# A change to a kernel

A Trainium2 kernel in raw Bass. Each change is traced through the code before it is run; then its result is given, and at the end why.

## The inputs

From the reference program:

~~~python
D_MODEL = 1024
BATCH = 1
SEQ = 512
DEPTH = 2
CHUNK = 64
RMS_EPS = 1e-6
DN_WIDTH = D_MODEL // 2
DN_DHEAD = 128
DN_HEADS = DN_WIDTH // DN_DHEAD
DN_CONV = 4
SA_WIDTH = D_MODEL // 4
SA_DHEAD = 64
SA_HEADS = SA_WIDTH // SA_DHEAD
SA_DKV = SA_DHEAD
IDX_HEADS = 4
IDX_DHEAD = 64
IDX_TOPK_MAX = 256
Q_BLOCK = 128
HG_WIDTH = D_MODEL // 4
HG_DHEAD = 64
HG_HEADS = HG_WIDTH // HG_DHEAD
D_MIX = DN_WIDTH + SA_WIDTH + HG_WIDTH
D_FF = 2816
FFN_CONV = 3
SPLIT_SIZES = (DN_WIDTH, DN_WIDTH, DN_WIDTH, DN_WIDTH, DN_HEADS, DN_HEADS,
               SA_WIDTH, SA_DKV, SA_DKV, IDX_HEADS * IDX_DHEAD, IDX_DHEAD, IDX_HEADS,
               HG_WIDTH, HG_WIDTH, HG_WIDTH, HG_WIDTH)
D_IN = sum(SPLIT_SIZES)
SPLIT_POINTS = tuple(int(p) for p in np.cumsum(SPLIT_SIZES)[:-1])
HEAD_DIM = 64
LRU_WIDTH = D_MODEL // 2
LRU_BLOCKS = LRU_WIDTH // HEAD_DIM
SB_HEADS = D_MODEL // 256
FOX_HEADS = D_MODEL // 256
SB_WIDTH = SB_HEADS * HEAD_DIM
CONV_WIDTH = 4
LRU_C = 8.0
def setup_inputs(seed=0):
    out = dict(first_inputs(seed))
    for name, value in second_inputs(seed + 1).items():
        if name != "x":
            out[name + "_2"] = value
    return out
def setup_inputs(seed=0):
    import zlib
    import numpy as np
    out = dict(_drawn_inputs(seed))
    spreads = {}
    factors = {'hg_lb': 7.337,
     'hg_norm': 2.996,
     'b_fgate_2': 34.216,
     'conv_b_2': 2.889,
     'b_rgate_2': 57.214,
     'b_igate_2': 32.888,
     'g_qk_2': 3.513}
    for name, (base, spread) in spreads.items():
        noise = np.random.default_rng([zlib.crc32(name.encode()), seed]).standard_normal(out[name].shape)
        drawn = base * np.exp(spread * noise) if base else spread * noise
        out[name] = __import__('jax').numpy.asarray(drawn.astype(out[name].dtype))
    for name, factor in factors.items():
        out[name] = (out[name] * factor).astype(out[name].dtype)
    return out
~~~

## The kernel

This version passes the check below. Parts that the changes do not touch are left out, as marked.

~~~python
from contextlib import ExitStack, contextmanager
import concourse.bass as bass
from concourse import mybir
F32 = mybir.dt.float32
F32R = mybir.dt.float32r
I32 = mybir.dt.int32
ALU = mybir.AluOpType
ACT = mybir.ActivationFunctionType
AX = mybir.AxisListType.X
P = 128
T = 512
NT = T // P
D = 1024
KD = D // P
DEPTH = 2
C = 64
NC = T // C
F = 2816
NF = F // P
# ... lines 20 to 26 left out
BESIDE = 4
# ... lines 28 to 43 left out
ADA_W = 384
# ... lines 45 to 74 left out
B_TAP, B_DNC, B_DNN, B_HGN, B_LB = 0, 2 * NF, 2 * NF + 48, 2 * NF + 49, 2 * NF + 50
# ... lines 76 to 79 left out
        self.sem = ctx.enter_context(nc.semaphore(name))
# ... lines 81 to 84 left out
    def next(self, eng, n=1):
        at = self.seen.setdefault(id(eng), [0, 0])
        at[1] += n
        eng.wait_ge(self.sem, at[0] + at[1])
# ... lines 89 to 114 left out
def program(nc, a, out):
    ctx = ExitStack()
    with ctx:
# ... lines 118 to 121 left out
        ps = ctx.enter_context(nc.psum_tensor("ps", [P, 8, 512], F32))
# ... lines 123 to 127 left out
        sq = sb("sq", P, 4, T)
        std = sb("std", P, T)
        rstd = sb("rstd", P, T)
        ident = sb("ident", P, P)
        stair = sb("stair", P, 63)
        ones = sb("ones", P, 512)
# ... lines 134 to 143 left out
        epsc = sb("epsc", P, 1)
# ... lines 145 to 258 left out
        FACTORS = (0, 7, 5, 6)
# ... lines 260 to 332 left out
        sq_ready = ev("sq_ready")
        sq_used = ev("sq_used")
        std_done = ev("std_done")
        rec_done = ev("rec_done")
# ... lines 337 to 412 left out
        nr_done = ev("nr_done")
        nr_std = ev("nr_std")
        nr_cast = ev("nr_cast")
# ... lines 416 to 464 left out
        def _(sp):
# ... lines 466 to 468 left out
            def slot(halves, i=None):
# ... lines 470 to 579 left out
            sp.dma_start(out_rows[:, 0:2, HALF:D], result[:, 0:2, HALF:D]).then_inc(out_done.sem, 16)
            sp.wait_ge(out_act.sem, 2)
            sp.dma_start(out_rows[:, 2:4, HALF:D], result[:, 2:4, HALF:D]).then_inc(out_done.sem, 16)
            sp.wait_ge(out_done.sem, 48)
        @block.gpsimd
        def _(g):
# ... lines 586 to 627 left out
            def conditioning(src, col):
                for n in range(NA * KD):
# ... lines 630 to 633 left out
                    at_ = n // KD * ADA_W
# ... lines 635 to 702 left out
        def _(s):
            link = Order(s, act_order)
            n_sq = [0]
            n_norm = [0]
# ... lines 707 to 714 left out
            def split(i=None, whole=False, first=None):
# ... lines 716 to 720 left out
                if first:
                    first()
# ... lines 723 to 726 left out
            def raw(dst, b, tiles_behind):
                at_ = mm_done.seen[id(s)]
                s.wait_ge(mm_done.sem, at_[0] + at_[1] - tiles_behind)
                s.activation(dst, ps[:, b, :], ACT.Copy).then_inc(v_raw.sem, 1)
                s.drain().then_inc(mm_free.sem, 1)
            def parts(shift=None):
                for k in range(KD):
                    h_sum.next(s)
                    if shift is None:
                        s.activation(hh[:, k, :], sq[:, k % 4, :], ACT.Copy).then_inc(h_hi.sem, 1)
                    else:
                        s.activation(hh[:, k, :], sq[:, k % 4, :], ACT.Identity, bias=shift(k))\
# ... lines 739 to 746 left out
            def square(src):
                if n_sq[0] >= 4:
                    s.wait_ge(sq_used.sem, n_sq[0] - 3)
                s.activation(sq[:, n_sq[0] % 4, :], src, ACT.Square).then_inc(sq_ready.sem, 1)
                n_sq[0] += 1
            def norm(srcs, n, before=None, rows=False):
# ... lines 753 to 756 left out
                s.wait_ge(sq_used.sem, n_sq[0])
                if n_norm[0]:
                    s.wait_ge(rec_done.sem, n_norm[0])
                n_norm[0] += 1
                R, N = (NT * len(srcs), P) if rows else (P, T)
                s.activation(std[0:R, 0:N], ps[0:R, 7, 0:N], ACT.Sqrt, bias=epsc[0:R, 0:1], scale=1.0 / n)\
                    .then_inc(std_done.sem, 1)
            def sum_square(k, src):
                if k == 0:
                    s.wait_ge(sq_used.sem, n_sq[0])
                if k >= 4:
                    s.wait_ge(sq_used.sem, n_sq[0] + k - 3)
                s.activation(sq[:, sum_slot(k), :], src, ACT.Square).then_inc(sq_ready.sem, 1)
                if k == KD - 1:
                    n_sq[0] += KD
            def wide_norm(srcs, before=None, summed=False):
                for k, src in enumerate(srcs):
                    if before:
                        before(k)
                    if summed:
                        sum_square(k, src)
# ... lines 778 to 784 stand in the diff
                link(s.activation(std[0:N, 0:cols], ps[0:N, b, 0:cols], ACT.Ln, bias=epsc[0:N, 0:1], scale=1.0 / n))
                s.activation(rstd[0:N, 0:cols], std[0:N, 0:cols], ACT.Exp, scale=-0.5).then_inc(nr_done.sem, 1)
            def softmax(lgb, prb, mxb, smb, pTb, beside=None):
                def exp(i):
# ... lines 789 to 792 left out
                    s.activation(prb[:, i % 4, 0:K], lgb[:, i % 4, 0:K], ACT.Exp, scale=-1.0,
                                 bias=mxb[:, i % 4:i % 4 + 1], accum_out=smb[:, i % 4, 0:1])\
# ... lines 795 to 809 left out
            def up_weight(i, j, h):
                at_ = P + B_TAP + h * NF + j
                return par[:, :, :].rearrange("p a b -> p (a b)")[:, bass.ds(i * 2 + at_, 1)]
            def ffn(func, conv_first, after=None):
                s.preload_act_table(func)
                def tap(i, j, h):
                    if conv_first:
                        act_ready.ring(s, 2) if h == 0 else None
                        s.activation(conv[:, h, j, :], ps[:, 2 * j + h, :], ACT.Copy, scale=up_weight(i, j, h))\
# ... lines 819 to 826 left out
                def pairs(i, turn, last=False):
                    for j in range(2):
                        split(turn, first=lambda: tap(i, j, 0), whole=last and j == 1)
                        gate(j)
                        split(turn, first=lambda: tap(i, j, 1), whole=last and j == 1)
# ... lines 832 to 845 left out
            def gates_softplus(dst, tmp, bias):
# ... lines 847 to 850 left out
            for n in range(NT):
                if n % 2 == 0:
                    s.wait_ge(x_loaded[n // 2].sem, 16)
                link(s.activation(hT[:, 2 * n:2 * n + 2, :].rearrange("p a b -> p (a b)"), xs[:, n, :], ACT.Square,
                                  accum_out=std[:, n:n + 1]))
            s.activation(std[:, NT:2 * NT], std[:, 0:NT], ACT.Sqrt, bias=epsc[:, 0:1], scale=1.0 / D)\
                .then_inc(nr_std.sem, 1)
            for l in range(DEPTH):
# ... lines 859 to 870 left out
                for n in range(2):
                    split(first=lambda: s.activation(cbuf[:, 1 - n, :], ps[:, n, :], ACT.Copy)
# ... lines 873 to 881 left out
                def tap(j):
                    if j >= 2:
                        s.wait_ge(silu_done.sem, j - 1)
                    s.activation(cbuf[:, j % 2, :], ps[:, j % 4, :], ACT.Copy,
                                 scale=par[:, 1, B_DNC + 36 + j:B_DNC + 37 + j]).then_inc(conv_tap.sem, 1)
# ... lines 887 to 890 left out
                def keep(j):
                    if j < 20:
                        s.activation(kept[j - 12], ps[:, j % 4, :], ACT.Silu).then_inc(mm_free.sem, 1)
                    else:
                        if j == 20:
                            s.wait_ge(ix_used.sem, 3)
                        s.activation(hk_in[j - 20], ps[:, j % 4, :], ACT.Sigmoid, scale=-1.0)
                        s.activation(hs[j - 20], ps[:, j % 4, :], ACT.Sigmoid)
                        s.drain().then_inc(mm_free.sem, 1)
                for j in range(22):
                    if j == 12:
                        silu(11)
                    split(first=lambda: tap(j) if j < 12 else keep(j))
# ... lines 904 to 912 left out
                        s.activation(cact[:, :], cs[:, :], ACT.Silu).then_inc(c_act.sem, 1)
                s.drain().then_inc(silu_done.sem, 1)
                g_in.next(s)
# ... lines 916 to 922 stand in the diff
                raw(cbuf[:, 0, :], 2, 1)
                link(s.activation(head[:, 3:4], head[:, 0:1], ACT.Exp))
                if not l:
# ... lines 926 to 928 left out
                link(s.activation(gtmp[0:4, :], gtmp[0:4, :], ACT.Exp, scale=-1.0))
                s.activation(gtmp[0:4, :], gtmp[0:4, :], ACT.Ln, bias=1.0).then_inc(g_soft.sem, 1)
                raw(cbuf[:, 1, :], 3, 0)
                def rates(i):
                    if 10 <= i < 12:
                        q = i - 10
                        s.activation(hs[q], hs[q], ACT.Ln, scale=lb[:, 1, q:q + 1], bias=lb[:, 2, q:q + 1])\
                            .then_inc(hg_b.sem, 1)
                softmax(lg, pr, mx, sm, pT, rates)
                for q in range(2):
                    s.activation(hk[q], hk_in[q], ACT.Copy, scale=lb[:, 1, q:q + 1]).then_inc(act_order.sem, 1)
# ... lines 940 to 942 left out
                def decay(m):
# ... lines 944 to 947 left out
                    s.activation(he[m % 2], he[m % 2], ACT.Exp, scale=-1.0).then_inc(hg_exp.sem, 1)
                def parted(m):
# ... lines 950 to 958 left out
                    for h in range(2):
                        s.activation(dst[:, :, h, :], src.rearrange("p (n c) -> p n c", c=c), ACT.Copy,
                                     scale=bdones[:, 64 * h:64 * h + 1]).then_inc(hg_ke.sem, 1)
# ... lines 962 to 1014 left out
                def deviation(N, cols, n):
                    s.wait_ge(sq_used.sem, n_sq[0])
                    s.wait_ge(rec_done.sem, n_norm[0])
                    n_norm[0] += 1
                    s.activation(std[0:N, 0:cols], ps[0:N, 7, 0:cols], ACT.Sqrt, bias=epsc[0:N, 0:1], scale=1.0 / n)\
                        .then_inc(std_done.sem, 1)
                for h in HEADS:
                    square(oraw[:, h, :])
                split()
# ... lines 1024 to 1030 stand in the diff
                for k in range(4):
                    if k == 2:
                        for q in range(2):
                            hg_oc.next(s)
# ... lines 1035 to 1037 left out
                deviation(P, 16, C)
# ... lines 1039 to 1053 left out
            for l in range(DEPTH):
# ... lines 1055 to 1064 left out
                def down_square(d):
                    if d == 1:
                        link(s.activation(hgw[:, 0:4], par[:, 1, B2_LAM:B2_LAM + 4], ACT.Abs))
                        s.activation(hgw[:, 4:8], hgw[:, 0:4], ACT.Exp, scale=-1.0).then_inc(g_abs.sem, 1)
# ... lines 1069 to 1079 left out
                def gate(j):
                    lr_gates.next(s)
                    s.activation(lr_t[j], ps[:, 5, :], ACT.Sigmoid, bias=par[:, 1, B2_BR + j:B2_BR + j + 1])\
                        .then_inc(act_order.sem, 1)
                    s.activation(lr_i[j], ps[:, 6, :], ACT.Sigmoid, bias=par[:, 1, B2_BI + j:B2_BI + j + 1])\
# ... lines 1085 to 1087 left out
                    s.activation(lr_t[j], lr_t[j], ACT.Tanh, scale=hgw[:, 12 + j:13 + j]).then_inc(lr_tanh.sem, 1)
                for n in range(3, 21):
# ... lines 1090 to 1092 left out
                    if n == 4:
# ... lines 1094 to 1096 left out
                        s.activation(ftmp[0:4, :], ftmp[0:4, :], ACT.Ln, bias=1.0).then_inc(ff_ln.sem, 1)
# ... lines 1098 to 1104 left out
                    if n == 17:
                        for j in range(4):
                            lr_rec.next(s)
                            s.activation(lr_t[j], lr_t[j], ACT.Sqrt).then_inc(lr_root.sem, 1)
# ... lines 1109 to 1115 left out
                def soft(h):
                    def first(b):
# ... lines 1118 to 1180 left out
            for n in (2, 3):
                s.wait_ge(out_tr.sem, NT + n + 1)
                s.activation(result[:, n, HALF:D], ps[:, 4 + n, :], ACT.Copy).then_inc(out_act.sem, 1)
        @block.tensor
        def _(pe):
# ... lines 1186 to 1188 left out
            n_sq = [0]
            n_norm = [0]
# ... lines 1191 to 1243 left out
            first = [None, None]
            def first_out(lo, half, ks, begin=False):
                if begin:
                    first[half] = parts_ready(True), bank()
                w, b = first[half]
# ... lines 1249 to 1260 left out
            def turn_raw(b, src):
                v_raw.next(pe)
                for n in range(NT):
                    m = pe.transpose(ps[:, b, n * P:(n + 1) * P], src[:, n * P:(n + 1) * P], ident[:])
                m.then_inc(v_turn.sem, 1)
            def norm_part(k, n, lhsT=None):
                sq_ready.next(pe)
                if k == 0 and n_norm[0]:
                    pe.wait_ge(std_done.sem, n_norm[0])
                pe.matmul(ps[:, 7, :], ones[:, 0:P] if lhsT is None else lhsT, sq[:, n_sq[0] % 4, :],
                          start=k == 0, stop=k == n - 1).then_inc(sq_used.sem, 1)
                n_sq[0] += 1
                if k == n - 1:
                    n_norm[0] += 1
            def norm(n, lhsT=None):
                for k in range(n):
# ... lines 1277 to 1293 stand in the diff
                pe.wait_ge(rec_done.sem, n_norm[0])
                for m in range(first, last):
# ... lines 1296 to 1303 stand in the diff
                    t, h = i // 4, i % 4
                    K, b = (t + 1) * P, LOGITS[i % 3]
                    if i >= 3:
# ... lines 1307 to 1309 left out
                def turned(i):
# ... lines 1311 to 1314 left out
                    for kt in range(i // 4 + 1):
                        m = pe.transpose(ps[:, TURNED[i % 2], kt * P:(kt + 1) * P],
                                         prb[:, i % 4, kt * P:(kt + 1) * P], ident[:])
# ... lines 1318 to 1337 left out
            def row_part(b, k, n):
                sq_ready.next(pe)
                if k == 0 and n_norm[0]:
                    pe.wait_ge(std_done.sem, n_norm[0])
                for t in range(NT):
                    m = pe.matmul(ps[0:NT, b, 0:P], stair[:, 31 - t:31 - t + NT],
                                  sq[:, n_sq[0] % 4, t * P:(t + 1) * P],
                                  start=k == 0 and t == 0, stop=k == n - 1 and t == NT - 1)
                m.then_inc(sq_used.sem, 1)
                n_sq[0] += 1
            def total_parts(b):
# ... lines 1349 to 1371 stand in the diff
                    m = pe.matmul(ps[:, b, t * P:(t + 1) * P], ident[:, t:t + 1].broadcast_to([P, P]),
                                  rstd[:, 0:P], start=True, stop=True)
                m.then_inc(nr_cast.sem, 1)
            def conditioned(n):
                ada_step.next(pe, KD)
                for j in range(AJ):
                    m = pe.matmul(ps[:, 5, bass.ds(n * AJ + j, 1)], ada_out[:, j * P:(j + 1) * P], ones[:, 0:1],
                                  start=True, stop=True)
                m.then_inc(ada_used.sem, 1)
            def out_part(ks):
                for n in range(NT):
                    for k in ks:
                        m = pe.transpose(ps[:, 4 + n, k % 4 * P:(k % 4 + 1) * P], xT[:, k, n * P:(n + 1) * P], ident[:])
                    if ks[-1] % 4 == 3:
                        m.then_inc(out_tr.sem, 1)
            def ffn(ada=False, squares=True, last=False):
# ... lines 1388 to 1399 left out
                for n in range(NF):
                    w = parts_ready()
                    for j in range(KD):
# ... lines 1403 to 1407 left out
                        at_ = slice(k * T, (k + 1) * T)
                        first = pe.matmul(ps[:, b, :], wh[:, w, j, :], ah[:, at_], start=k == 0, stop=False)
                        if j == 0 and n:
                            first.then_inc(mm_done.sem, 1)
                        pe.matmul(ps[:, b, :], wh[:, w, j, :], al[:, at_], start=False, stop=False)
                        m = pe.matmul(ps[:, b, :], wl[:, w, j, :], ah[:, at_], start=False, stop=k == NF - 1)
# ... lines 1414 to 1435 left out
            pe.transpose(ps[:, 4, 0:P], prow[:, 0, 0, 0, :], ident[:]).then_inc(pt_done.sem, 1)
            for n in range(NT):
# ... lines 1438 to 1440 left out
                    pe.wait_ge(xt_copied.sem, 2 * (n - 1))
                for o in range(2):
                    for k in range(4):
# ... lines 1444 to 1454 stand in the diff
                begin(l * (SLOTS_1 // 2), 2)
                enter(l)
                all_free()
# ... lines 1458 to 1466 left out
                for b, n_ in ((4, 0), (5, 1)):
                    for n in range(NT):
                        pe.transpose(ps[:, b, n * P:(n + 1) * P], cbuf[:, n_, n * P:(n + 1) * P], ident[:])
                pe.matmul(ps[0:4, 6, :], ident[:, 100:104], cbuf[:, 1, :], start=True, stop=True).then_inc(s_turn.sem, 1)
# ... lines 1471 to 1480 left out
                for n in range(22):
# ... lines 1482 to 1488 left out
                    if n == 6 and not l:
                        pe.wait_ge(ix_relu.sem, 12)
                        pe.wait_ge(p_loaded[2].sem, 16 * PARAM_LOADS[2])
                        for m in range(2, 8):
                            i = pe.transpose(ps[:, 4 + m // 4, m % 4 * P:(m % 4 + 1) * P],
                                             prow[:, m // 4, (m // 2) % 2, m % 2, :], ident[:])
                        i.then_inc(pt_done.sem, 1)
# ... lines 1496 to 1502 stand in the diff
                place[1] += 16
                turn_raw(BESIDE, cbuf[:, 0, :])
                pe.wait_ge(mm_free.sem, mm_free.seen[id(pe)][0] + mm_free.seen[id(pe)][1] + 2)
                def beside(i):
                    m = i // 2
                    if i % 2 and m < 8:
                        if m == 0:
                            pe.wait_ge(v_copied.sem, 1)
                            pe.wait_ge(rec_done.sem, n_norm[0])
                        else:
                            pe.wait_ge(bc_used.sem, m)
                        for t in range(NT):
                            j = NT * m + t
                            x = pe.matmul(ps[:, BESIDE, t * P:(t + 1) * P], ident[:, j:j + 1].broadcast_to([P, P]),
                                          rstd[:, 0:P], start=True, stop=True)
                        x.then_inc(bc_done.sem, 1)
                    if i == 2:
                        turn_raw(2, cbuf[:, 1, :])
                    if i == 4:
                        pe.wait_ge(v_copied.sem, 2)
                    if i == 17:
                        g_cum.next(pe)
                        pe.wait_ge(bc_used.sem, 8)
                        for n in range(NT):
                            for o, src in enumerate((gg, bet)):
                                at_ = 8 * n + 4 * o
                                x = pe.matmul(ps[:, BESIDE, at_:at_ + 4], src[0:4, n * P:(n + 1) * P],
                                              ident[0:4, 0:4], start=True, stop=True)
# ... lines 1531 to 1543 left out
                def turn(b, src):
                    for n in range(NT):
                        m = pe.transpose(ps[:, b, n * P:(n + 1) * P], src(n), ident[:])
# ... lines 1547 to 1549 left out
                def scores(b, j, i):
                    for c in range(NC):
                        n, r, at_ = c // 2, C * (c % 2), slice(c * C, (c + 1) * C)
                        m = pe.matmul(ps[r:r + C, b, n * C:(n + 1) * C], dnT[:, j, at_], dnT[:, i, at_],
# ... lines 1554 to 1565 left out
                def blocks(b, p, x, y):
                    for r, h, n, at_ in chunks(p):
                        m = pe.matmul(ps[r, b, at_], x[r, h, n, :], y[r, h, n, :], start=True, stop=True)
# ... lines 1569 to 1589 left out
                pe.transpose(ps[:, ring("LB"), 0:P], level[:, 5, :], ident[:]).then_inc(dn_p.sem, 1)
# ... lines 1591 to 1620 left out
                for h in range(5):
# ... lines 1622 to 1633 left out
                    if h in (2, 4):
                        bs = [ring("W", h // 2 - 1, e) for e in range(2)]
                        for k in range(2 * NC):
                            e, n, hh_ = k % 2, k // 2 % NT, k // NC
                            r, at_ = slice(C * e, C * e + C), slice((NT * hh_ + n) * C, (NT * hh_ + n + 1) * C)
# ... lines 1639 to 1644 left out
                for c in range(NC):
# ... lines 1646 to 1661 left out
                    if c == NC - 1:
                        for q in range(2):
                            hg_kd.next(pe)
                            for n_ in range(NT):
                                i = pe.transpose(ps[:, TURNS[q], n_ * P:(n_ + 1) * P],
                                                 hkd[:, q, n_ * P:(n_ + 1) * P], ident[:])
# ... lines 1668 to 1699 left out
                        i = pe.matmul(ps[ro:ro + 64, STATES[c % 2], n * P + q * 64:n * P + q * 64 + 64],
                                      kdT[r:r + 64, q, n * P + ro:n * P + ro + 64],
                                      hgi[r:r + 64, n, h * 64:h * 64 + 64], start=True, stop=True)
                i.then_inc(hg_ds.sem, 1)
# ... lines 1704 to 1710 stand in the diff
                inter(0)
                inter(1)
                pe.wait_ge(rec_done.sem, n_norm[0])
# ... lines 1714 to 1721 stand in the diff
                    for n in range(NT):
                        c = 8 * q + 2 * n
                        i = pe.matmul(ps[:, 7, c:c + 2], sq[:, n_sq[0] % 4, n * P:(n + 1) * P], bdones[:, 0:P:64],
                                      start=True, stop=True)
                    i.then_inc(sq_used.sem, 1)
                    n_sq[0] += 1
                def cast(q):
                    for n in range(NT):
                        for e in range(2):
                            c = 8 * q + 2 * n + e
                            i = pe.matmul(ps[64 * e:64 * e + 64, HG_FACTOR[q], n * P:(n + 1) * P],
                                          rstd[:, c:c + 1].broadcast_to([P, 64]), ident[:], start=True, stop=True)
# ... lines 1734 to 1742 left out
                n_norm[0] += 1
                first_out(ol[0], 1, (4, 5, 0, 1), True)
                pe.wait_ge(rec_done.sem, n_norm[0])
# ... lines 1746 to 1755 left out
            for l in range(DEPTH):
# ... lines 1757 to 1762 left out
                def column_sums(m):
                    sq_ready.next(pe)
                    if m == 0:
                        pe.wait_ge(std_done.sem, n_norm[0])
                    for t in range(NT):
                        c = 8 * m + 2 * t
                        i = pe.matmul(ps[:, 7, c:c + 2], sq[:, n_sq[0] % 4, t * P:(t + 1) * P], bdones[:, 0:P:64],
                                      start=True, stop=True)
                    i.then_inc(sq_used.sem, 1)
                    n_sq[0] += 1
                def column_cast(m):
                    if m == 0:
                        nr_done.next(pe)
                    for t in range(NT):
                        for e in range(2):
                            c = 8 * m + 2 * t + e
                            i = pe.matmul(ps[64 * e:64 * e + 64, FX_CAST[m], t * P:(t + 1) * P],
                                          rstd[:, c:c + 1].broadcast_to([P, 64]), ident[:], start=True, stop=True)
                    i.then_inc(nr_cast.sem, 1)
# ... lines 1782 to 1817 left out
                def scores(h):
# ... lines 1819 to 1825 left out
                    for b in range(NT):
                        N = T - b * P
# ... lines 1828 to 1866 left out
                def beside(i):
                    if i == 2:
                        row_cast(4)
                    if i == 8:
                        pe.wait_ge(o_set.sem, 4)
                        row_sums(4, 2)
                    if i == 11:
                        row_cast(4)
# ... lines 1875 to 1885 left out
                row_cast(4)
# ... lines 1887 to 1895 left out
        def _(v):
# ... lines 1897 to 1910 left out
            n_sq = [0]
# ... lines 1912 to 1927 left out
                return (n_mm[0] - 1) % 4
            def root():
                v.drain()
# ... lines 1931 to 1939 stand in the diff
                return ps[:, 1 + m % 3, :]
            def sum_add(k):
                v.wait_ge(sq_ready.sem, n_sq[0] + k + 1)
                if k > 1:
                    v.wait_ge(sq_used.sem, n_sq[0] + k - 1)
# ... lines 1945 to 1962 stand in the diff
                        i = v.tensor_tensor(hl[:, k, :], sq[:, k % 4, :], hh[:, k, :].bitcast(F32), ALU.subtract)
                    else:
                        i = v.scalar_tensor_tensor(hl[:, k, :], sq[:, k % 4, :], shift(k), hh[:, k, :].bitcast(F32),
                                                   ALU.add, ALU.subtract)
                    i.then_inc(h_ready.sem, 1)
                for k in range(KD + 1):
                    if k < KD:
                        v.scalar_tensor_tensor(sq[:, k % 4, :], xT[:, k, :], g(k), ps[:, 6, :], ALU.mult, ALU.mult)\
                            .then_inc(h_sum.sem, 1)
                    if k:
                        low(k - 1)
                v.drain()
            def post_norm(y, g, splits=0):
                wide_root(splits)
# ... lines 1977 to 1990 left out
            def taps(dst, b, w, n, bias=None):
                if bias is None:
                    link(v.tensor_scalar(dst, ps[:, b, :], w(n - 1), None, ALU.mult))
                else:
                    link(v.tensor_scalar(dst, ps[:, b, :], w(n - 1), bias, ALU.mult, ALU.add))
# ... lines 1996 to 2003 left out
            def softmax(lgb, prb, mxb, smb, mask, dst, beside=None):
# ... lines 2005 to 2012 left out
                def scale(i):
                    K = (i // 4 + 1) * P
                    at_exp.next(v)
                    link(v.reciprocal(smb[:, i % 4, 1:2], smb[:, i % 4, 0:1]))
# ... lines 2017 to 2156 left out
            def bounds():
                v.wait_ge(c_act.sem, 2)
                link(v.tensor_tensor(hgw[:, 12:14], hgw[:, 8:10], hgw[:, 10:12], ALU.add))
                link(v.reciprocal(hgw[:, 12:14], hgw[:, 12:14]))
# ... lines 2161 to 2168 left out
            for l in range(DEPTH):
                begin(2)
                enter(l)
                def block_1_gain(k):
                    return par[:, 0, A_G + k:A_G + k + 1]
                if l:
                    v.tensor_copy(par[:, :, :], pall[:, 0, l, :, :])
                    v.tensor_copy(head[:, 0:3], tiny[:, l, 0:3])
                    lower_bounds(l)
# ... lines 2178 to 2184 stand in the diff
                    v.tensor_copy(par[:, 1, :], pall[:, 0, 0, 1, :])
                    v.tensor_copy(head[:, 0:3], tiny[:, 0, 0:3])
                    v.drain().then_inc(par_ready.sem, 1)
                    v.sem_inc(pt_copied.sem, 1)
# ... lines 2189 to 2261 left out
                n_mm[0] += 12
                v.wait_ge(silu_done.sem, 13)
                def turned(b, dst):
# ... lines 2265 to 2271 stand in the diff
                    if i == 1:
                        g_soft.next(v)
                        link(v.tensor_scalar(head[:, 3:4], head[:, 3:4], -1.0, None, ALU.mult))
# ... lines 2275 to 2283 left out
                    if i % 2 == 0 and 2 <= i < 18:
                        j = i // 2 - 1
                        bc_done.next(v)
                        v.scalar_tensor_tensor(dnT[:, j, :], dnT[:, j, :], P ** -0.5 if j < 4 else 1.0,
                                               ps[:, BESIDE, :], ALU.mult, ALU.mult).then_inc(bc_used.sem, 1)
# ... lines 2289 to 2291 left out
                    if i == 18:
                        g_turn.next(v)
                        v.tensor_copy(gcol[:, :, :], ps[:, BESIDE, 0:32].rearrange("p (n c) -> p n c", n=NT))\
# ... lines 2295 to 2300 left out
                def exponent(m):
# ... lines 2302 to 2307 left out
                    v.tensor_tensor(he[m % 2].rearrange("p (n c) -> p n c", c=2 * L), src,
                                    src[:, :, L - 1:L].broadcast_to([P, T // (2 * L), 2 * L]), ALU.subtract)\
# ... lines 2310 to 2318 left out
                def selected(m):
# ... lines 2320 to 2322 left out
                    if m < HG_ITEMS:
# ... lines 2324 to 2327 left out
                        v.copy_predicated(dst[:, :, :, 1, :], mask.bitcast(I32).broadcast_to([P, 8, 64 // L, L]),
# ... lines 2329 to 2412 left out
                for h in range(5):
                    if h < 4:
                        src = four(made("KT", h))
                        v.tensor_tensor(kd[:, h, :, :], src, kdc[:, h, :, None].broadcast_to([P, NT, P]), ALU.mult)
                        v.tensor_tensor(kb[:, h, :, :], src, begcol[:, :, h:h + 1].broadcast_to([P, NT, P]), ALU.mult)
                        v.drain().then_inc(dn_v.sem, 1)
                        v.tensor_tensor(vb[:, h, :, :], four(made("VT", h)),
                                        gcol[:, :, 4 + h:5 + h].broadcast_to([P, NT, P]), ALU.mult)\
# ... lines 2421 to 2432 left out
                for c in range(NC):
# ... lines 2434 to 2451 left out
                    if c == 5:
                        for q in range(2):
                            v.tensor_tensor(hkd[:, q, :].rearrange("p (n c) -> p n c", c=C),
                                            chunk_end(hb[q]).broadcast_to([P, NC, C]),
# ... lines 2456 to 2470 left out
                for c in range(1, NC):
                    for q in range(2):
                        at_ = ((c - 1) // 2) * P + q * 64
                        i = v.scalar_tensor_tensor(hS[:, c, q, :], hS[:, c - 1, q, :], hgl[:, q, c - 1:c],
                                                   ps[:, STATES[(c - 1) % 2], at_:at_ + 64], ALU.mult, ALU.add)
                    if c < NC - 1:
# ... lines 2477 to 2483 stand in the diff
                                           ps[:, FACTORS[h], :], ALU.mult, ALU.mult).then_inc(bc_used.sem, 1)
                    v.wait_ge(bc_used.sem, 9 + h)
                    v.tensor_tensor(oT[:, h, :], oraw[:, h, :], zT[:, h, :], ALU.mult).then_inc(o_set.sem, 1)
# ... lines 2487 to 2497 left out
                std_done.next(v)
                v.reciprocal(rstd[:, 0:16], std[:, 0:16]).then_inc(rec_done.sem, 1)
                rec_done.next(v)
# ... lines 2501 to 2507 left out
                n_sq[0] += 22 if l else 14
# ... lines 2509 to 2517 left out
                pre_norm(lambda k: par[:, 0, A_G + 16 + k:A_G + 17 + k])
                n_sq[0] += KD
# ... lines 2520 to 2526 left out
            for l in range(DEPTH):
# ... lines 2528 to 2552 left out
                def columns(j):
# ... lines 2554 to 2582 left out
                def recurrence():
                    for j in range(4):
# ... lines 2585 to 2587 left out
                        v.reciprocal(lr_a[j], lr_a[j]).then_inc(lr_rec.sem, 1)
# ... lines 2589 to 2671 left out
                def raw(h, b):
                    N = T - b * P
# ... lines 2674 to 2678 left out
                def least(m):
                    N = T - m % NT * P
# ... lines 2681 to 2766 left out
                ffn(columns(1), lambda d, src: gated(src, 2, d).then_inc(x_ready.sem, 1), ada=l + 1 < DEPTH,
                    squares=l + 1 < DEPTH, last=l + 1 == DEPTH)
            for n in range(2):
                v.wait_ge(out_tr.sem, NT + n + 1)
                v.tensor_copy(result[:, n, HALF:D], ps[:, 4 + n, :]).then_inc(out_cp.sem, 1)
# ... lines 2772 to 2790 left out
~~~

## The check

Each version is built for the chip and then run in the instruction-level simulator with its race detector on. The run must end, and the outputs must be finite and agree with the reference within bounds. A version can fail by a data race, a semaphore race, a deadlock, NaN or inf, wrong values, a read of memory that it has not written, or a refusal by the build. The simulator fills memory that was never written with NaN and refuses most reads of bytes that still belong to an earlier tile.

## Change 1, to the kernel above

~~~diff
--- before.py
+++ after.py
@@ -778,7 +778,7 @@
                     else:
                         square(src)
                 s.wait_ge(sq_used.sem, n_sq[0])
-                s.activation(std[0:NT, 0:P], ps[0:NT, 7, 0:P], ACT.Sqrt, bias=epsc[0:NT, 0:1], scale=1.0 / D)\
+                s.activation(std[:, 0:NT], ps[:, 7, 0:NT], ACT.Sqrt, bias=epsc[:, 0:1], scale=1.0 / D)\
                     .then_inc(nr_std.sem, 1)
             def row_root(b, N, cols, n):
                 s.wait_ge(sq_used.sem, n_sq[0])
@@ -916,7 +916,7 @@
                 s.activation(bet[0:4, :], bet[0:4, :], ACT.Sigmoid).then_inc(act_order.sem, 1)
                 act_order.next(s)
                 s.wait_ge(sq_used.sem, n_sq[0])
-                s.activation(std[0:32, 0:P], ps[0:32, 7, 0:P], ACT.Sqrt, bias=epsc[0:32, 0:1])\
+                s.activation(std[:, 0:8 * NT], ps[:, 7, 0:8 * NT], ACT.Sqrt, bias=epsc[:, 0:1])\
                     .then_inc(std_done.sem, 1)
                 n_norm[0] += 1
                 s.preload_act_table_set("natural_log_exp_and_others")
@@ -1024,7 +1024,7 @@
                 s.wait_ge(at_out.sem, 16)
                 for k in (4, 5):
                     high_part(oT, k)
-                deviation(4 * NT, P, P)
+                deviation(P, 4 * NT, P)
                 for q in range(2):
                     hg_o.next(s)
                     s.activation(ho[:, q, :], ps[:, HG_INTER[q], :], ACT.Copy).then_inc(hg_c.sem, 1)
@@ -1277,17 +1277,16 @@
                     norm_part(k, n, lhsT)
             def row_norms(n):
                 for m in range(n):
-                    stair_part(m, n)
+                    column_part(m)
                 n_norm[0] += 1
-            def stair_part(m, n):
-                R = NT * n
+            def column_part(m):
                 sq_ready.next(pe)
                 if m == 0 and n_norm[0]:
                     pe.wait_ge(std_done.sem, n_norm[0])
                 for t in range(NT):
                     j = NT * m + t
-                    i = pe.matmul(ps[0:R, 7, 0:P], stair[:, 31 - j:31 - j + R],
-                                  sq[:, n_sq[0] % 4, t * P:(t + 1) * P], start=j == 0, stop=j == R - 1)
+                    i = pe.matmul(ps[:, 7, j:j + 1], sq[:, n_sq[0] % 4, t * P:(t + 1) * P], ones[:, 0:1],
+                                  start=True, stop=True)
                 i.then_inc(sq_used.sem, 1)
                 n_sq[0] += 1
             def row_casts(first, last):
@@ -1296,8 +1295,8 @@
                     bc_used.ring(pe, 3)
                     for t in range(NT):
                         j = NT * m + t
-                        i = pe.matmul(ps[:, 1 + m % 3, t * P:(t + 1) * P], ident[:, j:j + 1].broadcast_to([P, P]),
-                                      rstd[:, 0:P], start=True, stop=True)
+                        i = pe.matmul(ps[:, 1 + m % 3, t * P:(t + 1) * P], rstd[:, j:j + 1].broadcast_to([P, P]),
+                                      ident[:], start=True, stop=True)
                     i.then_inc(bc_done.sem, 1)
             def attention(q, k, v, second=False, beside=None):
                 def logits(i):
@@ -1349,23 +1348,40 @@
                 pe.wait_ge(sq_used.sem, n_sq[0] + KD - 2)
                 if n_norm[0]:
                     pe.wait_ge(std_done.sem, n_norm[0])
+                pe.matmul(ps[:, b, 0:NT], ident[:], stair[:, 0:NT], start=True, stop=False)
                 for j, slot in enumerate((0, sum_slot(KD - 1))):
                     if j:
                         sq_ready.next(pe, KD)
                     for t in range(NT):
-                        m = pe.matmul(ps[0:NT, b, 0:P], stair[:, 31 - t:31 - t + NT], sq[:, slot, t * P:(t + 1) * P],
-                                      start=j == 0 and t == 0, stop=j == 1 and t == NT - 1)
+                        m = pe.matmul(ps[:, b, t:t + 1], sq[:, slot, t * P:(t + 1) * P], ones[:, 0:1],
+                                      start=False, stop=j == 1 and t == NT - 1)
                     m.then_inc(sq_used.sem, 1)
                 n_sq[0] += KD
             def summed_norm():
                 total_parts(7)
-                row_cast(6)
+                wide_cast()
             def row_sums(b, n):
                 for k in range(n):
                     row_part(b, k, n)
             def wide_norm():
-                row_sums(7, KD)
-                row_cast(6)
+                for k in range(KD):
+                    sq_ready.next(pe)
+                    if k == 0:
+                        if n_norm[0]:
+                            pe.wait_ge(std_done.sem, n_norm[0])
+                        pe.matmul(ps[:, 7, 0:NT], ident[:], stair[:, 0:NT], start=True, stop=False)
+                    for t in range(NT):
+                        m = pe.matmul(ps[:, 7, t:t + 1], sq[:, n_sq[0] % 4, t * P:(t + 1) * P], ones[:, 0:1],
+                                      start=False, stop=k == KD - 1 and t == NT - 1)
+                    m.then_inc(sq_used.sem, 1)
+                    n_sq[0] += 1
+                wide_cast()
+            def wide_cast():
+                nr_done.next(pe)
+                for n in range(NT):
+                    m = pe.matmul(ps[:, 6, n * P:(n + 1) * P], rstd[:, n:n + 1].broadcast_to([P, P]), ident[:],
+                                  start=True, stop=True)
+                m.then_inc(nr_cast.sem, 1)
             def row_cast(b):
                 nr_done.next(pe)
                 for t in range(NT):
@@ -1444,11 +1460,7 @@
                         m = pe.transpose(ps[:, 2 * (n % 2) + o, k * P:(k + 1) * P],
                                          xs[:, n, (4 * o + k) * P:(4 * o + k + 1) * P], ident[:])
                     m.then_inc(xt_done.sem, 1)
-            nr_done.next(pe)
-            for n in range(NT):
-                m = pe.matmul(ps[:, 6, n * P:(n + 1) * P], rstd[:, n:n + 1].broadcast_to([P, P]), ident[:],
-                              start=True, stop=True)
-            m.then_inc(nr_cast.sem, 1)
+            wide_cast()
             pe.wait_ge(p_loaded[1].sem, 16 * PARAM_LOADS[1])
             pe.transpose(ps[:, 5, 0:P], prow[:, 0, 0, 1, :], ident[:]).then_inc(pt_done.sem, 1)
             for l in range(DEPTH):
@@ -1496,7 +1508,7 @@
                     if 9 <= n < 17:
                         if n == 9:
                             pe.wait_ge(ix_relu.sem, 12)
-                        stair_part(n - 9, 8)
+                        column_part(n - 9)
                 n_norm[0] += 1
                 tile(True)
                 tile(True)
@@ -1704,7 +1716,7 @@
                 intra(0)
                 intra(1)
                 for h in HEADS:
-                    stair_part(h, 4)
+                    column_part(h)
                 n_norm[0] += 1
                 hg_s.next(pe)
                 hg_qd.next(pe, 2)
@@ -1714,8 +1726,8 @@
                 for h in HEADS:
                     for t in range(NT):
                         j = NT * h + t
-                        i = pe.matmul(ps[:, FACTORS[h], t * P:(t + 1) * P], ident[:, j:j + 1].broadcast_to([P, P]),
-                                      rstd[:, 0:P], start=True, stop=True)
+                        i = pe.matmul(ps[:, FACTORS[h], t * P:(t + 1) * P], rstd[:, j:j + 1].broadcast_to([P, P]),
+                                      ident[:], start=True, stop=True)
                     i.then_inc(bc_done.sem, 1)
                 def sums(q):
                     sq_ready.next(pe)
@@ -1931,9 +1943,9 @@
                 std_done.next(v)
                 v.reciprocal(rstd[:, :], std[:, :]).then_inc(rec_done.sem, 1)
                 rec_done.next(v)
-            def row_roots(n):
+            def column_roots(n):
                 std_done.next(v)
-                v.reciprocal(rstd[0:NT * n, 0:P], std[0:NT * n, 0:P]).then_inc(rec_done.sem, 1)
+                v.reciprocal(rstd[:, 0:NT * n], std[:, 0:NT * n]).then_inc(rec_done.sem, 1)
                 rec_done.next(v)
             def factors(m):
                 bc_done.next(v)
@@ -1945,18 +1957,16 @@
                 v.tensor_tensor(sq[:, 0, :], sq[:, 0, :], sq[:, sum_slot(k), :], ALU.add).then_inc(sq_used.sem, 1)
                 if k == KD - 2:
                     n_sq[0] += KD
-            def wide_root(splits=0, columns=False):
+            def wide_root(splits=0, first=False):
                 v.drain()
                 nr_std.next(v)
-                if columns:
-                    v.reciprocal(rstd[:, 0:NT], std[:, NT:2 * NT]).then_inc(nr_done.sem, 1)
-                else:
-                    v.reciprocal(rstd[0:NT, 0:P], std[0:NT, 0:P]).then_inc(nr_done.sem, 1)
+                at_ = NT if first else 0
+                v.reciprocal(rstd[:, 0:NT], std[:, at_:at_ + NT]).then_inc(nr_done.sem, 1)
                 for n in range(splits):
                     split()
                 nr_cast.next(v)
-            def pre_norm(g, shift=None, splits=0, columns=False):
-                wide_root(splits, columns)
+            def pre_norm(g, shift=None, splits=0, first=False):
+                wide_root(splits, first)
                 def low(k):
                     h_hi.next(v)
                     if shift is None:
@@ -2178,7 +2188,7 @@
                     v.drain().then_inc(par_ready.sem, 1)
                     pre_norm(block_1_gain)
                 else:
-                    pre_norm(block_1_gain, splits=2, columns=True)
+                    pre_norm(block_1_gain, splits=2, first=True)
                     v.wait_ge(const_ready.sem, 2)
                     v.wait_ge(pt_done.sem, 2)
                     link(v.tensor_copy(pall[:, 0, 0, 1, :], ps[:, 5, 0:P]))
@@ -2265,7 +2275,7 @@
                     v_turn.next(v)
                     v.tensor_copy(dst, ps[:, b, :].rearrange("p (n c) -> p n c", n=NT)).then_inc(v_copied.sem, 1)
                 pick(4)
-                row_roots(8)
+                column_roots(8)
                 pick(4)
                 turned(BESIDE, hgi[:, :, 0:P])
                 def beside(i):
@@ -2477,7 +2487,7 @@
                         link(i)
                     else:
                         i.then_inc(hg_s.sem, 1)
-                row_roots(4)
+                column_roots(4)
                 def normed(h):
                     bc_done.next(v)
                     v.scalar_tensor_tensor(oraw[:, h, :], oraw[:, h, :], par[:, 1, B_DNN:B_DNN + 1],
~~~

### Trace

1. Hunks in diff order.
 - ACT `wide_norm`: Sqrt now takes `ps[:, 7, 0:NT]` to `std[:, 0:NT]`; `nr_std` unchanged.
 - ACT block 1 q/k norm: `ps[:, 7, 0:8 * NT]` to `std[:, 0:32]`; `std_done`.
 - ACT `deviation(P, 4 * NT, P)`: `std[:, 0:16]`.
 - PE `stair_part` becomes `column_part`: one-column matmuls into bank 7, column j.
 - PE `row_casts`: operands swapped.
 - PE `total_parts`, `wide_norm`, new `wide_cast`: a zero seed from `stair[:, 0:NT]`, then accumulation into columns 0..3; cast into bank 6.
 - PE prologue calls `wide_cast()`.
 - PE tile loop: `column_part(n - 9)` for n = 9..16.
 - PE delta head norm: `column_part(h)`, and the `FACTORS` cast swapped.
 - DVE: `row_roots` becomes `column_roots`; `wide_root` and `pre_norm` take `first`; callers updated.

2. Algebra of one column. `pe.matmul(ps[:, 7, j:j + 1], sq[:, slot, t * P:(t + 1) * P], ones[:, 0:1], ...)` computes lhsT.T @ rhs, so partition p gets the sum over 128 channels of sq for token t*128+p. With m=0 columns 0..3 are written, m=3 gives 12..15, m=7 gives 28..31. Every matmul has `start=True`. That clears bits over bank 7 but not data, per the Trainium skill's PSUM page, and nothing accumulates here, so earlier columns survive. Counts of `sq_used` stay one per m.

3. Does the accumulated form in `wide_norm` keep its sums? The seed `pe.matmul(ps[:, 7, 0:NT], ident[:], stair[:, 0:NT], start=True, stop=False)` uses stair columns 0..3. The old window `stair[:, 31 - j:31 - j + R]` of `stair_part`, with R = 32 and j up to 31, must have its ones at column 31 to select row j, so columns 0..3 are zeros. The seed writes zeros and sets the bits of columns 0..3 in all quadrants. For k=0, t=0, `start=False` adds; k=4 and k=7 also add. No later `first_mm` hits bank 7 inside the group. Only column 3 gets a `stop`; that flag has no effect on the chip. The seed comes after the `std_done` wait at k=0, and bank 7's next reader waits on `sq_used`. The sums hold.

4. `total_parts`: the seed follows the `sq_used` and `std_done` waits, then slots 0 and `sum_slot(KD - 1)` are added, two `sq_used` increments as before. The left-out lines do not show whether another caller passes a bank other than 7; the printed one is `total_parts(7)`, paired with `wide_cast()`.

5. ACT and DVE for the wide norm. ACT writes `std[:, 0:NT]`; DVE reads `std[:, at_:at_ + NT]` with at_=0, and writes `rstd[:, 0:NT]`. For the first norm the prologue writes `std[:, NT:2 * NT]` and `first=True` gives at_=4. `wide_cast` uses `rstd[:, n:n + 1].broadcast_to([P, P])` as lhsT and `ident[:]` as rhs: out[p, c] = sum_k rstd[k, n]*ident[k, c] = rstd[c, n]. That is the factor of token n*128+c on every partition. Correct, and the same form the prologue had.

6. Delta output norm. `column_part(h)` for four heads gives columns 0..15; `deviation(P, 4 * NT, P)` covers `std[:, 0:16]`; `column_roots(4)` covers `rstd[:, 0:16]`; the cast uses `rstd[:, j:j + 1]` with j = NT*h+t, up to 15. Producer and consumer agree, after `pe.wait_ge(rec_done.sem, n_norm[0])`.

7. Block 1 q/k norm, producers. n=9 gives m=0, n=16 gives m=7, columns 0..31. ACT takes the root of `ps[:, 7, 0:8 * NT]`; `column_roots(8)` leaves `rstd[:, 0:32]`. So rstd[p, j] with j = 4*m+t is the factor for item m, token t*128+p. Who casts these out? Not the `FACTORS` loop, which belongs to step 6. DVE consumes them in `v.scalar_tensor_tensor(dnT[:, j, :], dnT[:, j, :], ..., ps[:, BESIDE, :], ...)` after `bc_done.next(v)`, for even i from 2 to 16.

8. Bank `BESIDE` is filled by the PE function `beside(i)` passed beside attention. Its printed text is `x = pe.matmul(ps[:, BESIDE, t * P:(t + 1) * P], ident[:, j:j + 1].broadcast_to([P, P]), rstd[:, 0:P], start=True, stop=True)`. Was it altered by a hunk? The neighbouring hunk at old line 1496 ends at `tile(True)`, and no other hunk covers the loop. It keeps the row layout: out[p, c] = rstd[j, c].

9. By hand. i=1, m=0, t=0, j=0: the output is rstd[0, c] for c=0..127. In columns 0..31 that is the factor of items 0..7 at tokens 0, 128, 256, 384, spread over tokens 0..31; columns 32..127 were not written by this norm at all. i=7, m=3, t=2, j=14: rstd[14, c], again 32 unrelated factors and 96 old values. i=15, m=7, t=3, j=31: rstd[31, c], likewise. The wanted value was rstd[c, j]. Every normalised q and k in `dnT` gets a wrong factor.

10. Could the 96 columns be never-written bytes, holding NaN instead? Before the change the same matmul contracted all 128 partitions of `rstd[:, 0:P]` after a root that wrote only rows 0..31. NaN in rows 32..127 would have poisoned it, since 0*NaN is NaN. So those rows were finite in the passing version. The filling line is left out; if it covers whole rows of all partitions, rows 0..31 are finite too. A finite outcome is the likelier one, with NaN or an overflow in the delta-rule inverse as residual risk.

11. Synchronisation of that stale cast: `rec_done` at `n_norm[0]`, `bc_used`, `bc_done` are unchanged, so no wait breaks and nothing hangs. `rstd` is still read after its reciprocal.

12. Remaining place: ACT `norm(..., rows)` still names `std[0:R, 0:P]`, which no longer fits `row_norms`. Whether any left-out line calls that pair is not shown, and both printed `row_roots` callers were renamed. It is not needed for the verdict.

13. Weighing. Steps 2 to 6 are consistent. Steps 8 and 9 give a certain layout mismatch on every schedule: the producers of the q/k factors moved to columns while the cast in `beside` still selects rows. The build and the ordering should be untouched, so the forecast is finite but wrong outputs from the delta heads, with non-finite values as the second possibility.

Verdict before the run: it gives wrong values (chance of passing: 3 in 100).

### Result

The version produced NaN or inf.

~~~text
NonfiniteError: ps has 1109 nonfinite elements, 6.768798828125%
~~~

## Trying a fix

Steps 8 and 9 name the fault; step 10's overflow is the outcome. The message's 1109 is 6.77% of 16384, one 128-by-128 write of `ps`; 1109 is no multiple of 128, so likely an overflow downstream of `beside`. Dormant `norm(rows=True)`, step 12, keeps the same row layout.

~~~diff
--- before.py
+++ after.py
@@ -759,5 +759,5 @@
                     s.wait_ge(rec_done.sem, n_norm[0])
                 n_norm[0] += 1
-                R, N = (NT * len(srcs), P) if rows else (P, T)
+                R, N = (P, NT * len(srcs)) if rows else (P, T)
                 s.activation(std[0:R, 0:N], ps[0:R, 7, 0:N], ACT.Sqrt, bias=epsc[0:R, 0:1], scale=1.0 / n)\
                     .then_inc(std_done.sem, 1)
@@ -1526,6 +1526,6 @@
                         for t in range(NT):
                             j = NT * m + t
-                            x = pe.matmul(ps[:, BESIDE, t * P:(t + 1) * P], ident[:, j:j + 1].broadcast_to([P, P]),
-                                          rstd[:, 0:P], start=True, stop=True)
+                            x = pe.matmul(ps[:, BESIDE, t * P:(t + 1) * P], rstd[:, j:j + 1].broadcast_to([P, P]),
+                                          ident[:], start=True, stop=True)
                         x.then_inc(bc_done.sem, 1)
                     if i == 2:
~~~

The cast now yields `rstd[c, j]` on every partition, the factor that `dnT` needs, from columns 0 to 31 which `column_roots(8)` writes. Waits and increments stay as they were, and the operands are already ordered before this loop. The `norm` line matters only if a left-out call passes `rows=True`. The remaining risk is a fault after the delta rule that the overflow hid, such as in a left-out caller of `total_parts`; passing is likely. Chance of passing: 88 in 100.

The patched version passed the check.

The run confirms the turned cast in `beside`: the version passed in the simulator, though it was not run on a chip. The patch cures the fault and gives up no overlap or part of the change. The hunk in `norm` was not tested alone, so it is not proven; "Dormant" guesses at left-out callers. The pass does not show which instruction produced the non-finite values, so that they came by overflow stays an inference. The message gives only a count and a share: 16384 elements also fit 64 by 256 or 32 by 512, and it does not say that they were one write.

## Why change 1 failed

By the Trainium skill's tensor-engine page a matmul gives lhsT.T @ rhs, so the operand order in a cast decides whether it picks a row or a column. Before the change `stair_part` put sum j in row j of bank 7, and `ident[:, j:j + 1]` picked that row; writer and reader agreed. A chip would multiply by wrong factors too.

The trace in hindsight. Steps 7 to 9 reached the unconverted cast, and their counts of m = i // 2, eight items, 32 columns written and 96 not hold. Step 9 overstates a little with "32 unrelated factors" and "Every normalised q and k": at c = j, one token in each 128, `rstd[j, c]` and `rstd[c, j]` are the same element, so that factor is right.

Steps 10 and 13 went wrong. Step 10 judged "A finite outcome is the likelier one" and step 13 forecast "finite but wrong outputs". Both went from finite factors to finite results, naming non-finite values only as a residual risk or second possibility. Step 10 followed never-written bytes, but neither step followed the magnitudes through the products.

The printed code offered the warning: `dnT` is multiplied by itself in `scores`, and `blocks` multiplies block by block, so a lost normalisation can be compounded instead of carried through once. That made a non-finite result a serious candidate; the printed lines alone do not fix its size, since the fill of `rstd` and parts of the chain are left out.

Step 12's doubt about ACT `norm` with `rows` was not seen as a fault in the run. The patched version turns that line as well, but whether any call reaches it is not shown.

To carry over. When a change turns a buffer from rows to columns, check the selection in every reader of that buffer, including those in no hunk. If a missed reader supplies normalising factors to chained products, follow the magnitudes before forecasting finite errors.
